# A change to a kernel

A Trainium2 kernel in Tile. Each change is traced through the code before it is run; then its result is given, and at the end why.

## The inputs

From the reference program:

~~~python
D_MODEL = 1024
BATCH = 1
SEQ = 128
DEPTH = 2
DEC_BATCH = 1
DEC_SEQ = 512
PAST_LEN = 128
N_GROUPS = 4
GROUP_W = D_MODEL // N_GROUPS
HEAD_DIM = 64
CONV_CH = GROUP_W
CONV_WIDTH = 3
SGU_W = GROUP_W
SGU_HEADS = SGU_W // HEAD_DIM
CHUNK = 128
MLA_HEADS = 4
MLA_NOPE = 64
MLA_ROPE = 32
MLA_V = GROUP_W // MLA_HEADS
MLA_Q_LORA = D_MODEL // 4
MLA_KV_LORA = D_MODEL // 8
SWA_HEADS = GROUP_W // HEAD_DIM
SWA_KV_HEADS = 2
SWA_GROUP = SWA_HEADS // SWA_KV_HEADS
SWA_WINDOW = 128
SWA_BLOCK = 128
Q_BLOCK = 128
MLP_HIDDEN = 4 * D_MODEL
GRID_W = 64
ROPE_THETA = 10000.0
EPS = 1e-6
N_MOD = 6
IN_COLS = 3 * CONV_CH + 2 * SGU_W + MLA_Q_LORA + MLA_KV_LORA + MLA_ROPE + (SWA_HEADS + 2 * SWA_KV_HEADS) * HEAD_DIM
MLA_SCALE = (MLA_NOPE + MLA_ROPE) ** -0.5
SWA_SCALE = HEAD_DIM ** -0.5
NEG_INF = -1e30
kernel_name = 'hybrid_flow_prefix_step'
~~~

The reference program's inputs, by name, type and shape:

~~~text
x_prompt: float32 [1, 128, 1024]
x_sample: float32 [1, 512, 1024]
cache_mla_ckv: float32 [1, 2, 128, 128]
cache_mla_kpe: float32 [1, 2, 128, 32]
cache_swa_k: float32 [1, 2, 128, 2, 64]
cache_swa_v: float32 [1, 2, 128, 2, 64]
c: float32 [1, 1024]
c_ctx: float32 [1024]
w_ada: float32 [2, 1024, 6144]
b_ada: float32 [2, 6144]
norm1: float32 [2, 1024]
norm2: float32 [2, 1024]
w_in: float32 [2, 1024, 2208]
conv_w: float32 [2, 3, 256]
sgu_norm: float32 [2, 256]
sgu_w: float32 [2, 4, 128, 128]
sgu_b: float32 [2, 4, 128]
mla_q_norm: float32 [2, 256]
mla_w_q_up: float32 [2, 256, 384]
mla_kv_norm: float32 [2, 128]
mla_w_kv_up: float32 [2, 128, 512]
swa_sink: float32 [2, 4]
w_out: float32 [2, 1024, 1024]
mlp_w1: float32 [2, 1024, 4096]
mlp_w2: float32 [2, 4096, 1024]
final_norm: float32 [1024]
~~~

## The kernel

This version passes the check below. Parts that the changes do not touch are left out, as marked.

~~~python
from contextlib import ExitStack
import numpy as np
import concourse.bass as bass
import concourse.tile as tile
from concourse import mybir
from concourse._compat import with_exitstack
from concourse.masks import make_identity
F32 = mybir.dt.float32
F32R = mybir.dt.float32r
BF16 = mybir.dt.bfloat16
AF = mybir.ActivationFunctionType
ALU = mybir.AluOpType
AX = mybir.AxisListType
PSUM = bass.MemoryType.PSUM
D = 1024
KT = 8
LAT = 512
CTX = 128
TOK = LAT + CTX
DEPTH = 2
HID = 4096
EPS = 1e-6
MLA_SCALE = 96 ** -0.5
SWA_SCALE = 0.125
GELU_C = 0.044715
K_FIRST = (0, 1, 2, 3, 6, 7, 4, 5)
NB = 4
C1 = ((1, 1),)
C2 = ((1, 1, 0), (1, 0, 0))
GELU_S = float(np.sqrt(2.0 / np.pi))
HALVES = ((0, 384), (384, 256))
REGIONS = (((0, 384, 0),), ((384, 128, 0), (512, 128, 1)))
U_SQ, U_SK, U_AC, U_AX, U_AB = 0, 2, 3, 5, 7
U_W1 = 9
U_W2 = 41
N_UNITS = 73
V_BADA, V_N1, V_N2, V_QN, V_CW, V_SB, V_END = 0, 48, 56, 64, 66, 72, 76
R_KV, R_SG, R_SINK, R_END = 0, 128, 384, 388
@with_exitstack
def step_kernel(ctx, tc, xT, wf, wt, wt3, wo1, wo2, wq, wkvs, wada, wnat, wnat2, vec, rows, fnorm, cvec, cache, kpec,
                masks, rope_s, rope_q, rope_k, o_y, o_ckv, o_kpe, o_k, o_v):
    nc = tc.nc
    const = ctx.enter_context(tc.tile_pool(name="const", bufs=1))
    lay = ctx.enter_context(tc.tile_pool(name="lay", bufs=1))
    pool_a = ctx.enter_context(tc.tile_pool(name="pa", bufs=12))
    pool_b = ctx.enter_context(tc.tile_pool(name="pb", bufs=6))
    pool_p = ctx.enter_context(tc.tile_pool(name="pp", bufs=5))
    pool_t = ctx.enter_context(tc.tile_pool(name="pt", bufs=3))
    rawp = ctx.enter_context(tc.tile_pool(name="raw", bufs=3))
    hlp = ctx.enter_context(tc.tile_pool(name="hl", bufs=4))
    t2 = ctx.enter_context(tc.tile_pool(name="t2", bufs=3))
    sm = ctx.enter_context(tc.tile_pool(name="sm", bufs=2))
    mm = ctx.enter_context(tc.tile_pool(name="mm", bufs=2, space=PSUM))
    fl = ctx.enter_context(tc.tile_pool(name="fl", bufs=2, space=PSUM))
    s2 = ctx.enter_context(tc.tile_pool(name="s2", bufs=2, space=PSUM))
    uid = [0]
    def nm(s):
        uid[0] += 1
        return f"{s}_{uid[0]}"
    turn = [0]
    def bank(s="bk", which=None):
        if which is None:
            which = turn[0]
            turn[0] ^= 1
        return (mm, fl)[which].tile([128, 512], F32, tag=("mm", "fl")[which], name=nm(s))
    def bank2(s="bk2"):
        return s2.tile([128, 2, 512], F32, tag="s2", name=nm(s))
    def ta(shape, s, dt=F32R):
        return pool_a.tile(shape, dt, tag="a", name=nm(s))
    def tb(shape, s, dt=F32R):
        return pool_b.tile(shape, dt, tag="b", name=nm(s))
    def tp(shape, s):
        return pool_p.tile(shape, F32, tag="p", name=nm(s))
    def tt(shape, s, dt=F32R):
        return pool_t.tile(shape, dt, tag="t", name=nm(s))
    def pair():
        return [ta([128, 2, TOK], "y") for _ in range(2)]
    def tmp2(shape, s):
        return t2.tile(shape, F32, tag="t2", name=nm(s))
    def f(ap):
        return ap.bitcast(F32)
    x = const.tile([128, KT, TOK], F32, name="x")
    cb = const.tile([128, 2, D], F32, name="cb")
    cs = const.tile([128, 2, KT], F32, name="cs")
    nc.sync.dma_start(out=cs, in_=cvec)
    vecs = []
    for l in range(DEPTH):
        vecs.append(const.tile([128, V_END], F32, name=f"vec{l}"))
    nc.sync.dma_start(out=vecs[0], in_=vec[0])
    for k in range(0, KT, 2):
        nc.scalar.dma_start(out=x[:, k:k + 2, :], in_=xT[:, k:k + 2, :])
    ident = const.tile([128, 128], F32, name="ident")
    make_identity(nc, ident)
    ones = const.tile([128, 1], F32, name="ones")
    nc.vector.memset(ones, 1.0)
    mhalf = const.tile([128, 8], F32, name="mhalf")
    nc.gpsimd.memset(mhalf, -0.5)
    fn = const.tile([128, KT], F32, name="fn")
    msk = const.tile([128, 768], BF16, name="msk")
    rq = const.tile([128, TOK], F32, name="rq")
    def late_consts():
        wide = tt([128, 768], "wide", F32)
        nc.sync.dma_start(out=wide, in_=masks)
        nc.vector.tensor_copy(msk, wide)
        nc.sync.dma_start(out=vecs[1], in_=vec[1])
        nc.sync.dma_start(out=rq, in_=rope_q)
        nc.sync.dma_start(out=fn, in_=fnorm)
    ce = const.tile([128, 2, KT], F32, name="ce")
    nc.scalar.activation(ce, cs, AF.Exp, scale=-1.0)
    nc.vector.tensor_scalar_add(ce, ce, 1.0)
    nc.vector.reciprocal(ce, ce)
    nc.vector.tensor_mul(cs, cs, ce)
    def broadcast_c():
        for g in range(2):
            for j in range(2):
                ps = bank("cb")
                for i in range(4):
                    k = 4 * j + i
                    nc.tensor.matmul(ps[:, 128 * i:128 * (i + 1)], lhsT=cs[:, g, k:k + 1].to_broadcast([128, 128]),
                                     rhs=ident, start=True, stop=True)
                nc.scalar.copy(cb[:, g, 512 * j:512 * (j + 1)], ps)
    modt = [const.tile([128, 2, 48], F32, name=f"mod{l}") for l in range(DEPTH)]
    mods = [[modt[l][:, g, :] for g in range(2)] for l in range(DEPTH)]
    gains = [[[const.tile([128, KT], F32, name=f"gain{l}{g}{n}") for n in range(2)] for g in range(2)]
             for l in range(DEPTH)]
    def ada_tile(l, ct, pool=None):
        raw = pool([128, D], "adaw", F32) if pool else rawp.tile([128, D], F32, tag="raw", name=nm("adaw"))
        nc.sync.dma_start(out=raw, in_=wada[l, ct])
        junk = bank2("junk").rearrange("p a b -> p (a b)")
        for g in range(2):
            nc.vector.tensor_tensor_reduce(
                out=raw if g else junk, in0=raw, in1=cb[:, g, :], op0=ALU.mult, op1=ALU.add, scale=1.0,
                scalar=vecs[l][:, V_BADA + ct:V_BADA + ct + 1], accum_out=mods[l][g][:, ct:ct + 1])
        v, k = divmod(ct, KT)
        if v in (1, 4):
            gain(l, v // 4, k, 1)
    def gain(l, n, k, w):
        base, c0 = (V_N1, V_N2)[n], (KT, 4 * KT)[n] + k
        for g in range(2):
            nc.vector.scalar_tensor_tensor(
                out=gains[l][g][n][:, k:k + w], in0=mods[l][g][:, c0:c0 + w], scalar=1.0,
                in1=vecs[l][:, base + k:base + k + w], op0=ALU.add, op1=ALU.mult)
    class AdaRows:
        def __init__(self, k0, nk):
            self.k0, self.nk = k0, nk
            self.ps = bank2("adar") if nk == 4 else bank("adar").rearrange("p (v n) -> p v n", v=2)
        def step(self, k, raw):
            w = 128 * self.nk
            for v in range(2):
                nc.tensor.matmul(self.ps[0:2, v, :], lhsT=cs[:, :, k], rhs=raw[:, w * v:w * v + w],
                                 start=(k == 0 and (v == 0 or self.nk == 4)),
                                 stop=(k == KT - 1 and (v == 1 or self.nk == 4)))
        def finish(self):
            k0, nk = self.k0, self.nk
            r = ta([128, 2, 128 * nk], "adas", F32)
            nc.scalar.copy(r[0:2], self.ps[0:2])
            pt = bank("adat")
            for v in range(2):
                for k in range(nk):
                    c0 = 2 * (nk * v + k)
                    nc.tensor.transpose(pt[:, c0:c0 + 2], r[0:2, v, 128 * k:128 * k + 128], ident[0:2, 0:2])
            for v in range(2):
                c0 = KT * v + k0
                nc.vector.tensor_tensor(
                    out=modt[0][:, :, c0:c0 + nk].rearrange("p g k -> p k g"),
                    in0=pt[:, 2 * nk * v:2 * nk * (v + 1)].rearrange("p (k g) -> p k g", g=2),
                    in1=vecs[0][:, V_BADA + c0:V_BADA + c0 + nk].unsqueeze(2).to_broadcast([128, nk, 2]), op=ALU.add)
            gain(0, 0, k0, nk)
    def ada_stream():
        for v in range(2, 6):
            for k in range(KT):
                yield 0, v * KT + k
        for ct in range(48):
            yield 1, ct
    ada_it = ada_stream()
    def ada_steps(n, pool=None):
        for _ in range(n):
            t = next(ada_it, None)
            if t is not None:
                ada_tile(*t, pool)
    def load_unit(src, n=1024, pool=False):
        raw = rawp.tile([128, 1024], F32, tag="raw", name=nm("raw"))
        nc.sync.dma_start(out=raw[:, :n], in_=src)
        hl = hlp.tile([128, 2, 1024], F32R, tag="hl", name=nm("hl"))
        nc.scalar.copy(hl[:, 0, :n], raw[:, :n])
        (nc.gpsimd if pool else nc.vector).tensor_sub(hl[:, 1, :n], raw[:, :n], f(hl[:, 0, :n]))
        return hl
    def transpose(out, src):
        nc.tensor.transpose(out, src, ident)
    def mm3(out, lhs, rhs, start, stop):
        nc.tensor.matmul(out, lhsT=lhs[0], rhs=rhs[0], start=start, stop=False)
        nc.tensor.matmul(out, lhsT=lhs[0], rhs=rhs[1], start=False, stop=False)
        nc.tensor.matmul(out, lhsT=lhs[1], rhs=rhs[0], start=False, stop=stop)
    def split(h_out, l_out, src):
        nc.scalar.copy(h_out, src)
        nc.vector.tensor_sub(l_out, src, f(h_out))
    class Norm:
        def __init__(self):
            self.rb = None
            self.s = tp([128, TOK], "ss")
        def add(self, k, t0, n, pool=False):
            if k == 0:
                nc.scalar.activation(self.s[:, t0:t0 + n], x[:, k, t0:t0 + n], AF.Square)
                return
            sq = tmp2([128, 384], "sq")
            nc.scalar.activation(sq[:, :n], x[:, k, t0:t0 + n], AF.Square)
            (nc.gpsimd if pool else nc.vector).tensor_add(self.s[:, t0:t0 + n], self.s[:, t0:t0 + n], sq[:, :n])
        def start(self):
            for k in range(KT):
                for t0, n in HALVES:
                    self.add(k, t0, n)
            self.rb = tp([128, TOK], "rbs")
            for half in range(2):
                rb = self.rstd(half)
                t0, n = HALVES[half]
                nc.scalar.copy(self.rb[:, t0:t0 + n], rb[:, :n])
        def rstd(self, half):
            t0, n = HALVES[half]
            nt = n // 128
            two = bank2("rb")
            rb, ps = two[:, 0, :], two[:, 1, :]
            for i in range(nt):
                nc.tensor.matmul(ps[:, i:i + 1], lhsT=self.s[:, t0 + 128 * i:t0 + 128 * (i + 1)],
                                 rhs=ones, start=True, stop=True)
            st = sm.tile([128, 2, 4], F32, tag="nst", name=nm("nst"))
            nc.vector.tensor_scalar(out=st[:, 0, :nt], in0=ps[:, :nt], scalar1=1.0 / D, scalar2=EPS,
                                    op0=ALU.mult, op1=ALU.add)
            nc.gpsimd.tensor_tensor(out=st[:, 1, :nt], in0=st[:, 0, :nt], in1=mhalf[:, :nt], op=ALU.pow)
            for i in range(nt):
                nc.tensor.matmul(rb[:, 128 * i:128 * (i + 1)],
                                 lhsT=st[:, 1, i:i + 1].to_broadcast([128, 128]), rhs=ident,
                                 start=True, stop=True)
            return rb
    def first_modulate():
        h = [ta([128, 2, TOK], "h") for _ in range(KT)]
        ar = AdaRows(0, 4)
        norm = Norm()
        broadcast_c()
        norm.start()
        for k in range(KT):
            raw = (tb if k % 2 == 0 or k >= 6 else tt)([128, D], "adan", F32)
            nc.sync.dma_start(out=raw, in_=wnat[k])
            ar.step(k, raw)
        ts = [None] * KT
        for i in range(3):
            two = ta([128, 2, TOK], "xr", F32)
            ts[2 * i], ts[2 * i + 1] = two[:, 0, :], two[:, 1, :]
        ts[6], ts[7] = tp([128, TOK], "xr"), tp([128, TOK], "xr")
        for k in range(KT):
            nc.vector.tensor_mul(ts[k], x[:, k, :], norm.rb)
        ar.finish()
        for k in (6, 7):
            ada_tile(0, k, tb)
            ada_tile(0, KT + k, tb)
        ar = AdaRows(4, 2)
        for k in range(0, KT, 2):
            raw = tb([128, 2, 512], "adan", F32)
            nc.sync.dma_start(out=raw, in_=wnat2[:, k:k + 2, :])
            for i in range(2):
                ar.step(k + i, raw[:, i, :])
        ar.finish()
        for k in K_FIRST:
            t = ts[k]
            for t0, n, g in ((0, LAT, 0), (LAT, CTX, 1)):
                nc.scalar.activation(t[:, t0:t0 + n], t[:, t0:t0 + n], AF.Identity,
                                     scale=gains[0][g][0][:, k:k + 1], bias=mods[0][g][:, k:k + 1])
            nc.scalar.copy(h[k][:, 0, :], t)
            nc.vector.tensor_sub(h[k][:, 1, :], t, f(h[k][:, 0, :]))
        late_consts()
        return h
    class Modulate:
        def __init__(self, norm, l, which):
            self.norm, self.l, self.which, self.sh = norm, l, which, (0, 24)[which]
            self.h, self.rb = [None] * KT, [None] * 2
        def step(self, half, k):
            if half == 0:
                self.h[k] = ta([128, 2, TOK], "h")
            if k == 0:
                self.rb[half] = self.norm.rstd(half)
            b0 = HALVES[half][0]
            t = tmp2([128, 384], "mt")
            for t0, n, g in REGIONS[half]:
                o = t0 - b0
                nc.vector.scalar_tensor_tensor(
                    out=t[:, o:o + n], in0=x[:, k, t0:t0 + n], scalar=gains[self.l][g][self.which][:, k:k + 1],
                    in1=self.rb[half][:, o:o + n], op0=ALU.mult, op1=ALU.mult)
            for t0, n, g in REGIONS[half]:
                o = t0 - b0
                shift = mods[self.l][g][:, self.sh + k:self.sh + k + 1]
                hh = self.h[k][:, 0, t0:t0 + n]
                nc.scalar.activation(hh, t[:, o:o + n], AF.Identity, bias=shift)
                nc.vector.scalar_tensor_tensor(
                    out=self.h[k][:, 1, t0:t0 + n], in0=t[:, o:o + n], scalar=shift,
                    in1=f(hh), op0=ALU.add, op1=ALU.subtract)
    class Final:
        def __init__(self, norm):
            self.norm, self.rb, self.h = norm, [None] * 2, None
        def step(self, half, k):
            t0, n = HALVES[half]
            if k == 0:
                self.rb[half] = self.norm.rstd(half)
            if k % 2 == 0:
                self.y = ta([128, 2, 384], "yo", F32)
            nc.vector.scalar_tensor_tensor(out=self.y[:, k % 2, :n], in0=x[:, k, t0:t0 + n], scalar=fn[:, k:k + 1],
                                           in1=self.rb[half][:, :n], op0=ALU.mult, op1=ALU.mult)
            if k % 2:
                (nc.sync if k % 4 == 1 else nc.scalar).dma_start(out=o_y[:, k - 1:k + 1, t0:t0 + n],
                                                                 in_=self.y[:, :, :n])
    def act(h, k, t0, n):
        return h[k][:, 0, t0:t0 + n], h[k][:, 1, t0:t0 + n]
    def gate_add(ps, m, half, l, gate, norm):
        b0 = HALVES[half][0]
        for t0, n, g in REGIONS[half]:
            nc.vector.scalar_tensor_tensor(
                out=x[:, m, t0:t0 + n], in0=ps[:, t0 - b0:t0 - b0 + n],
                scalar=mods[l][g][:, gate + m:gate + m + 1], in1=x[:, m, t0:t0 + n],
                op0=ALU.mult, op1=ALU.add)
        if norm is not None:
            norm.add(m, *HALVES[half], m < 6)
    def layer(l, h, next_norm, nxt):
        vl = vecs[l]
        row = lay.tile([128, R_END], F32, tag="row", name=nm("row"))
        nc.sync.dma_start(out=row, in_=rows[l].partition_broadcast(128))
        nsink = lay.tile([128, 4], F32, tag="nsink", name=nm("nsink"))
        nc.vector.tensor_scalar_mul(nsink, row[:, R_SINK:R_SINK + 4], -1.0)
        sink = row[:, R_SINK:R_SINK + 4]
        def tm_block(srcs, kn, cols, evac):
            seq = (0, 1, 3, 2) if l == 0 else (0, 1, 2, 3)
            us = {i: load_unit(srcs[i], kn * cols, l == 0) for i in seq}
            ks = [i * kn + k for i in seq for k in range(kn)]
            if l == 0:
                ada_steps(4, tt)
            for tiles in ((0, 1, 2), (3, 4)):
                if len(tiles) == 3:
                    pss = {t: bank("tm") for t in tiles}
                else:
                    two = bank2("tm")
                    pss = {t: two[:, i, :] for i, t in enumerate(tiles)}
                for i in seq:
                    u = us[i]
                    for t in tiles:
                        for k in range(kn):
                            kk = i * kn + k
                            mm3(pss[t][:, :cols], act(h, kk, 128 * t, 128),
                                (u[:, 0, k * cols:(k + 1) * cols], u[:, 1, k * cols:(k + 1) * cols]),
                                kk == ks[0], kk == ks[-1])
                for t in tiles:
                    evac(t, pss[t])
        st = lay.tile([128, 3, 8], F32, tag="st", name=nm("st"))
        rstd = lay.tile([128, 3, 8], F32, tag="rstd", name=nm("rstd"))
        def tm_rstd(kind, tiles, width, pre=1.0):
            a, b = tiles[0], tiles[-1] + 1
            nc.vector.tensor_scalar(out=st[:, kind, a:b], in0=st[:, kind, a:b], scalar1=pre / width,
                                    scalar2=EPS, op0=ALU.mult, op1=ALU.add)
            nc.gpsimd.tensor_tensor(out=rstd[:, kind, a:b], in0=st[:, kind, a:b], in1=mhalf[:, a:b], op=ALU.pow)
        def sumsq(kind, t, src):
            junk = tmp2([128, 256], "junk")
            nc.scalar.activation(junk[:, :src.shape[-1]], src, AF.Square, accum_out=st[:, kind, t:t + 1])
        cq = tb([128, 5, 256], "cq", F32)
        ckp = tb([128, 1280], "ckp", F32)
        ckv = ckp[:, 0:640].rearrange("p (t d) -> p t d", t=5)
        kp = ckp[:, 640:1280].rearrange("p (t d) -> p t d", t=5)
        def evac_q(t, ps):
            nc.scalar.copy(cq[:, t, :], ps[:, :256])
            sumsq(0, t, ps[:, :256])
            nc.scalar.copy(kp[:, t, 0:32], ps[:, 256:288])
            if t in (2, 4):
                tiles = (0, 1, 2) if t == 2 else (3, 4)
# ... lines 369 to 389 left out
        def gelu2(out, ps):
            a = tmp2([128, 256], "ga")
            nc.scalar.activation(a, ps, AF.Square)
            nc.vector.scalar_tensor_tensor(out=a, in0=a, scalar=1.0 / GELU_C, in1=ps, op0=ALU.add, op1=ALU.mult)
            nc.scalar.activation(a, a, AF.Tanh, scale=GELU_S * GELU_C)
            nc.vector.scalar_tensor_tensor(out=out, in0=a, scalar=1.0, in1=ps, op0=ALU.add, op1=ALU.mult)
# ... lines 396 to 410 left out
        vctx = lay.tile([128, 128], F32, tag="vctx", name=nm("vctx"))
# ... lines 412 to 448 left out
        def next_unit():
            while fillers and len(loaded) < 2:
                src = fillers.pop(0)
                loaded.append(load_unit(src, src.shape[-1]))
            return loaded.pop(0)
# ... lines 454 to 467 left out
        def run(gen):
            for _ in gen:
                pass
# ... lines 471 to 475 left out
        xc = lay.tile([128, 3, 128], F32, tag="xc", name=nm("xc"))
# ... lines 477 to 497 left out
        def sgu_fm():
            for c in range(2):
                for t0, n in HALVES:
                    ps = bank("sgut", 1)
                    for i in range(n // 128):
                        transpose(ps[:, 128 * i:128 * (i + 1)], u_t[:, t0 // 128 + i, 128 * c:128 * (c + 1)])
                    yield
                    nc.scalar.activation(y_sgu[c][:, 0, t0:t0 + n], ps[:, :n], AF.Copy, scale=0.5)
                    nc.vector.scalar_tensor_tensor(
                        out=y_sgu[c][:, 1, t0:t0 + n], in0=ps[:, :n], scalar=0.5,
                        in1=f(y_sgu[c][:, 0, t0:t0 + n]), op0=ALU.mult, op1=ALU.subtract)
        y_conv = pair()
        cbuf = [None] * 4
        def conv_c(c):
            pc = yield from fm_tile()
            t, y = tt([128, TOK], "ct", F32), tp([128, TOK], "cy")
            cbuf[2 * c], cbuf[2 * c + 1] = t, y
            for (t0, n), ps in zip(HALVES, pc):
                nc.scalar.copy(t[:, t0:t0 + n], ps[:, :n])
        def conv_x(c):
            t, y = cbuf[2 * c], cbuf[2 * c + 1]
            px = yield from fm_tile()
            for (t0, n), ps in zip(HALVES, px):
                nc.vector.tensor_mul(t[:, t0:t0 + n], t[:, t0:t0 + n], ps[:, :n])
            w = vl[:, V_CW + 3 * c:V_CW + 3 * c + 3]
            nc.scalar.activation(y, t, AF.Copy, scale=w[:, 1:2])
            for a, b in ((0, LAT), (LAT, TOK)):
                nc.vector.scalar_tensor_tensor(out=y[:, a + 1:b], in0=t[:, a:b - 1], scalar=w[:, 0:1],
                                               in1=y[:, a + 1:b], op0=ALU.mult, op1=ALU.add)
                nc.vector.scalar_tensor_tensor(out=y[:, a:b - 1], in0=t[:, a + 1:b], scalar=w[:, 2:3],
                                               in1=y[:, a:b - 1], op0=ALU.mult, op1=ALU.add)
        def conv_b(c):
            y = cbuf[2 * c + 1]
            pb = yield from fm_tile()
            for (t0, n), ps in zip(HALVES, pb):
                nc.vector.tensor_mul(y[:, t0:t0 + n], y[:, t0:t0 + n], ps[:, :n])
            split(y_conv[c][:, 0, :], y_conv[c][:, 1, :], y)
        y_swa = pair()
        RNG = ((0, 3), (0, 4), (1, 4), (2, 3))
        MSK = (384, 128, 128, 0)
        ORDER = ((0, 1, 2, 3), (2, 3, 4, 1))
        def finish(pv, dst, kt, r0, q0, n):
            yt = tmp2([128, 256], "yt")
            r = slice(r0, r0 + 64)
            nc.scalar.copy(yt[0:64, :n], pv[64:128, :n])
            nc.vector.tensor_add(yt[r, :n], pv[0:64, :n], yt[0:64, :n])
            split(dst[kt][r, 0, q0:q0 + n], dst[kt][r, 1, q0:q0 + n], yt[r, :n])
        PS, PTS = {}, {}
        def swa_front(i):
# ... lines 547 to 549 left out
            S = bank2("S")
            P = PS[i] = [tp([128, 512], "P") for _ in range(2)]
            a = sm.tile([128, 4, 2], F32, tag="as", name=nm("as"))
# ... lines 553 to 572 left out
        def swa_back(i):
            hq, hf = divmod(i, 2)
            n, g = divmod(hq, 2)
            P = PS.pop(i)
            PT = [tt([128, 2, 2, 256], "PT") for _ in range(2)]
# ... lines 578 to 600 left out
        def ctx_softmax(S, P, snk):
            a = sm.tile([128, 4, 4], F32, tag="ac", name=nm("ac"))
# ... lines 603 to 620 left out
        def ctx_transpose(P):
            ps = bank("ptc", 0)
            for i in range(4):
                transpose(ps[:, 128 * i:128 * i + 128], P[:, i, :])
            nc.scalar.copy(P.rearrange("p a b -> p (a b)"), ps)
        def swa_ctx_front():
            S2 = bank2("sc")
            S = [S2[:, i // 2, 128 * (i % 2):128 * (i % 2) + 128] for i in range(4)]
            for hq in range(4):
                n, g = divmod(hq, 2)
                r = slice(64 * n, 64 * n + 64)
                nc.tensor.matmul(S[hq], lhsT=xc[r, g, :], rhs=xc[r, 2, :], start=True, stop=True)
            P = PS["ctx"] = tt([128, 4, 128], "pc", F32)
            ctx_softmax(S, P, True)
            yield
        def swa_ctx_back():
            P = PS.pop("ctx")
            ctx_transpose(P)
            yield
            pv = bank("pvc", 0).rearrange("p (n q) -> p n q", n=4)
            for hq in range(4):
                n, g = divmod(hq, 2)
                nc.tensor.matmul(pv[64 * g:64 * g + 64, n, :], lhsT=vctx[:, 64 * n:64 * n + 64],
                                 rhs=P[:, hq, :], start=True, stop=True)
            for n in range(2):
                split(y_swa[n][:, 0, LAT:], y_swa[n][:, 1, LAT:], pv[:, n, :])
        def out_tile(m, half, parts, nrm):
            t0, n = HALVES[half]
            ps = bank("out", 1)
            for i, (k, u, c0) in enumerate(parts):
                mm3(ps[:, :n], (u[:, 0, c0:c0 + 128], u[:, 1, c0:c0 + 128]), act(ys, k, t0, n),
                    i == 0, i == len(parts) - 1)
            gate_add(ps, m, half, l, 16, nrm)
        def parts1(u):
            return [(k, u, 128 * k) for k in range(6)]
        def out1(m):
            parts = parts1(next_unit())
            out_tile(m, 0, parts, None)
            if m < NB:
                yield
                out_tile(m, 1, parts, None)
            if l == 0 and m < 3:
                ada_steps(1)
# ... lines 664 to 678 left out
        ckx = lay.tile([128, 2, 128], F32R, tag="ckx", name=nm("ckx"))
        kx = lay.tile([128, 4, 128], F32, tag="kx", name=nm("kx"))
        qx = lay.tile([128, 4, 128], F32, tag="qx", name=nm("qx"))
        vm = [ta([128, 5, 2, 2, 64], "vm") for _ in range(2)]
        vmx = lay.tile([128, 256], F32, tag="vmx", name=nm("vmx"))
        kk = [tb([128, 2, TOK], "kk") for _ in range(2)]
        NOPE = (slice(0, 64), slice(64, 128))
        ROPE = (slice(64, 128), slice(0, 64))
# ... lines 687 to 767 left out
        def mla_front(i):
            hd, hf = divmod(i, 2)
            ke, qq = kk[hd % 2], qqs[hd]
            P = PS[i] = [tp([128, TOK], "Pm") for _ in range(2)]
            a = sm.tile([128, 4, 2], F32, tag="as", name=nm("as"))
            for j in range(2):
                c = 2 * hf + j
                S = bank2("S")
# ... lines 776 to 785 left out
        def mla_back(i):
            hd, hf = divmod(i, 2)
            P = PS.pop(i)
            PT = [tt([128, 2, 2, 256], "PTm") for _ in range(3)]
            for b in range(3):
                ps = bank("pt", 0)
                nk = 2 if b < 2 else 1
                for i in range(nk):
                    kt = 2 * b + i
                    for j in range(2):
                        transpose(ps[:, 256 * i + 128 * j:256 * i + 128 * j + 128],
                                  P[j][:, 128 * kt:128 * kt + 128])
                split(PT[b][:, 0, 0:nk].rearrange("p a b -> p (a b)"),
                      PT[b][:, 1, 0:nk].rearrange("p a b -> p (a b)"), ps[:, :256 * nk])
                if b:
                    yield
            pv = bank("pv", 0)
            seq = [(s, kt) for kt in range(4) for s in range(2)] + [(1, 4), (0, 4)]
            for z, (s, kt) in enumerate(seq):
                v = vm[hd // 2][:, kt, hd % 2]
                lhs = v.rearrange("p s d -> p (s d)") if s == 0 else v[:, 0, :]
                nc.tensor.matmul(pv[0:128 if s == 0 else 64, 0:256], lhsT=lhs, rhs=PT[kt // 2][:, s, kt % 2, :],
                                 start=(z == 0), stop=(z == len(seq) - 1))
            finish(pv, y_mla, hd // 2, 64 * (hd % 2), 256 * hf, 256)
        def mla_ctx_front():
            S = bank2("sc")[:, 0, :].rearrange("p (h k) -> p h k", h=4)
            for hd in range(4):
                nc.tensor.matmul(S[:, hd, :], lhsT=qx[:, hd, :], rhs=kx[:, hd, :], start=True, stop=True)
            P = PS["ctx"] = tp([128, 4, 128], "pc")
            ctx_softmax(S, P, False)
            yield
        def mla_ctx_back():
            P = PS.pop("ctx")
            ctx_transpose(P)
            yield
            pv = bank("pvc", 0).rearrange("p (n q) -> p n q", n=4)
            for hd in range(4):
                r0 = 64 * (hd % 2)
                nc.tensor.matmul(pv[r0:r0 + 64, hd // 2, :], lhsT=vmx[:, 64 * hd:64 * hd + 64],
                                 rhs=P[:, hd, :], start=True, stop=True)
            for n in range(2):
                split(y_mla[n][:, 0, LAT:], y_mla[n][:, 1, LAT:], pv[:, n, :])
        qqs = [None] * 4
        def q_pair(pair):
            for i in range(2):
                qqs[2 * pair + i] = (tb if pair == 0 else ta)([128, 2, LAT], "qq")
            yield from mla_q(pair, qqs[2 * pair:2 * pair + 2])
        y_mla = []
        def side():
            yield from qk(1)
            yield
            for c in range(2):
                yield from conv_c(c)
                yield
                yield from conv_x(c)
                yield
                yield from conv_b(c)
                yield
        def pairs(fronts, backs, fill, counts):
            run(fronts[0])
            for i, back in enumerate(backs):
                if i + 1 < len(fronts):
                    run(fronts[i + 1])
                n = counts[i % len(counts)]
                for z in range(len(n)):
                    for _ in range(n[z]):
                        next(fill, None)
                    next(back, None)
                run(back)
        def load_up():
            up["kv"] = load_unit(wkvs[l, :, 0:512], 512)
            up["q"] = load_unit(wq[l])
        run(qk(2))
        run(qk(0))
# ... lines 860 to 865 left out
        for piece in (mla_ckv(), mla_cq(), mla_kpe(), mla_k(0), q_pair(0), mla_v()):
            run(piece)
        y_mla.extend(tb([128, 2, TOK], "ymla") for _ in range(2))
        ys = y_conv + y_sgu + y_swa + y_mla
        def side2():
            for m in range(8):
                yield from out1(m)
                yield
        def second():
            run(mla_k(1))
            run(q_pair(1))
            yield from mla_front(4)
        s_ = side2()
        pairs([mla_front(i) for i in range(4)] + [second(), mla_front(5), mla_ctx_front(), mla_front(6), mla_front(7)],
              [mla_back(i) for i in range(6)] + [mla_ctx_back(), mla_back(6), mla_back(7)], s_, C2)
        run(s_)
        norm2 = Norm()
        mod = Modulate(norm2, l, 1)
        uo = [load_unit(wo2[l, i]) for i in range(2)]
        def parts2(m):
            return [(6 + k, uo[m // 4], 512 * k + 128 * (m % 4)) for k in range(2)]
        def out2(m, half, parts):
            out_tile(m, half, parts, norm2)
        for m in range(8):
            out2(m, 0, parts2(m))
        for m in range(NB):
            out2(m, 1, parts2(m))
        done = 0
        for m in range(NB, 8):
            out2(m, 1, parts1(load_unit(wo1[l, m], 768)) + parts2(m))
            while m > NB and done * (7 - NB) < 6 * (m - NB):
                mod.step(0, done)
                done += 1
        mod.step(0, 6)
        mod.step(0, 7)
        h2 = mod.h
        def mlp1_tile(u, ui, half):
            t0, n = HALVES[half]
            ps = bank("w1")
            for k in range(KT):
                mm3(ps[:, :n], (u[:, 0, 128 * k:128 * (k + 1)], u[:, 1, 128 * k:128 * (k + 1)]),
                    act(h2, k, t0, n), k == 0, k == KT - 1)
            r, q = tp([128, 384], "rr")[:, :n], tp([128, 384], "rq")[:, :n]
            hh = ui[:, 0, t0:t0 + n]
            nc.scalar.activation(r, ps[:, :n], AF.Relu)
            nc.gpsimd.tensor_mul(q, r, r)
            nc.scalar.activation(hh, r, AF.Square)
            nc.vector.tensor_sub(ui[:, 1, t0:t0 + n], q, f(hh))
        def mlp1(j):
            ut = [(ta if j % 2 == 0 else tb)([128, 2, TOK], "u") for _ in range(4)]
            if j == 0:
                us = [load_unit(wf[l, U_W1 + i], pool=True) for i in range(4)]
                for half in range(2):
                    for i in range(4):
                        mlp1_tile(us[i], ut[i], half)
                        if half == 0 and i == 0:
                            for k in range(KT):
                                mod.step(1, k)
            else:
                for i in range(4):
                    u = load_unit(wf[l, U_W1 + 4 * j + i])
                    for half in range(2):
                        mlp1_tile(u, ut[i], half)
                    if l == 0:
                        ada_steps(2 if j == 1 else 1)
            return ut
        def mlp2_tile(ut, u, m, half, nrm):
            t0, n = HALVES[half]
            ps = bank("w2")
            for k in range(4):
                c0 = 256 * k + 128 * (m % 2)
                mm3(ps[:, :n], (u[:, 0, c0:c0 + 128], u[:, 1, c0:c0 + 128]), act(ut, k, t0, n), k == 0, k == 3)
            gate_add(ps, m, half, l, 40, nrm)
        def mlp2(j, ut):
            if j < 7:
                for i in range(4):
                    u = load_unit(wf[l, U_W2 + 4 * j + i])
                    for m in (2 * i, 2 * i + 1):
                        for half in range(2):
                            mlp2_tile(ut, u, m, half, None)
                    if l == 0:
                        ada_steps(1)
            else:
                us = [load_unit(wf[l, U_W2 + 4 * j + i]) for i in range(4)]
                for m in range(8):
                    mlp2_tile(ut, us[m // 2], m, 0, next_norm)
                for m in range(8):
                    mlp2_tile(ut, us[m // 2], m, 1, next_norm)
                    if m >= 2:
                        nxt.step(0, m - 2)
                for half, k in ((0, 6), (0, 7)) + tuple((1, k) for k in range(KT)):
                    nxt.step(half, k)
        prev = mlp1(0)
        for j in range(8):
            cur = prev
            if j < 7:
                prev = mlp1(j + 1)
            mlp2(j, cur)
    h = first_modulate()
    for l in range(DEPTH):
        norm = Norm()
        nxt = Modulate(norm, l + 1, 0) if l + 1 < DEPTH else Final(norm)
        layer(l, h, norm, nxt)
        h = nxt.h
def _rope(dim):
    rows = LAT // 64
    row = np.repeat(np.arange(rows, dtype=np.float32), 64)
    col = np.tile(np.arange(64, dtype=np.float32), rows)
    half = dim // 2
    inv = (np.float32(10000.0) ** (-np.arange(0, half, 2, dtype=np.float32) / np.float32(half))).astype(np.float32)
    ar, ac = row[:, None] * inv[None], col[:, None] * inv[None]
    ang = np.concatenate([ar, ar, ac, ac], axis=-1)
    sign = np.ones(dim, np.float32)
    q = dim // 4
    sign[0:q] = -1
    sign[2 * q:3 * q] = -1
    return np.cos(ang).astype(np.float32), (np.sin(ang) * sign).astype(np.float32)
def _fm(v):
    return np.swapaxes(v.reshape(v.shape[:-1] + (-1, 128)), -1, -2)
def _units(w, kts, cols):
    return w.reshape(kts, 128, cols).transpose(1, 0, 2).reshape(128, kts * cols)
def _pack(inp):
    c = np.ascontiguousarray
    a = {}
    xx = np.concatenate([inp["x_sample"][0], inp["x_prompt"][0]], axis=0)
    a["xT"] = c(xx.T.reshape(KT, 128, TOK).transpose(1, 0, 2))
    w_in = inp["w_in"]
    ab, ac, ax, u, v, cq, ckv, kpe, sq, sk, sv = np.split(
        w_in, np.cumsum([256, 256, 256, 256, 256, 256, 128, 32, 256, 128]), axis=-1)
    wf = np.empty((DEPTH, N_UNITS, 128, 1024), np.float32)
    wt = np.empty((DEPTH, 2, 4, 128, 768), np.float32)
    wt3 = np.empty((DEPTH, 4, 128, 576), np.float32)
# ... lines 998 to 1001 left out
    for l in range(DEPTH):
        s4 = sq[l].reshape(D, 2, 2, 64)
        for g in range(2):
            wf[l, U_SQ + g] = _units(s4[:, :, g, :].reshape(D, 128), KT, 128)
        wf[l, U_SK] = _units(sk[l], KT, 128)
        for i in range(2):
            s = slice(128 * i, 128 * i + 128)
            wf[l, U_AC + i] = _units(ac[l][:, s], KT, 128)
            wf[l, U_AX + i] = _units(ax[l][:, s], KT, 128)
            wf[l, U_AB + i] = _units(ab[l][:, s], KT, 128)
        w = inp["w_out"][l]
        w = np.concatenate([w[0:512], w[768:1024], w[512:768]])
# ... lines 1014 to 1023 left out
        b0 = np.concatenate([u[l], ckv[l]], axis=-1)
# ... lines 1025 to 1041 left out
    wa = inp["w_ada"][0].reshape(KT, 128, 6, D)
# ... lines 1043 to 1056 left out
    a["kpec"] = c(np.tile(inp["cache_mla_kpe"][0].transpose(0, 2, 1), (1, 4, 1)))
# ... lines 1058 to 1060 left out
    prev = np.where(j >= i, 0, big).astype(np.float32)
# ... lines 1062 to 1074 left out
_ORDER = ["xT", "wf", "wt", "wt3", "wo1", "wo2", "wq", "wkvs", "wada", "wnat", "wnat2", "vec", "rows", "fnorm", "cvec", "cache", "kpec",
          "masks", "rope_s", "rope_q", "rope_k"]
_OUTS = [(128, KT, TOK), (DEPTH, 128, 128), (DEPTH, 128, 32), (DEPTH, 128, 128), (DEPTH, 128, 128)]
def kernel(**inputs):
# ... lines 1079 to 1083 left out
    for name in _ORDER:
        arr = packed[name]
        arrays[f"in_{name}"] = arr
        args.append(nc.dram_tensor(f"in_{name}", arr.shape, mybir.dt.from_np(arr.dtype), kind="ExternalInput").ap())
    for i, shape in enumerate(_OUTS):
        args.append(nc.dram_tensor(f"out_{i}", shape, F32, kind="ExternalOutput").ap())
# ... lines 1090 to 1098 left out
~~~

## The check

Each version is built for the chip and then run in the instruction-level simulator with its race detector on. The run must end, and the outputs must be finite and agree with the reference within bounds. A version can fail by a data race, a semaphore race, a deadlock, NaN or inf, wrong values, a read of memory that it has not written, or a refusal by the build. The simulator fills memory that was never written with NaN and refuses most reads of bytes that still belong to an earlier tile. Tile gives a tile its slot at its first write; tiles of one tag take their slots in the order in which the code first writes them, while other ready work may be reordered; a deadlock over slots is found when the kernel is built. The race detector takes semaphore waits and drains, with what follows from them, as order. Queue order serves between TensorE's matmuls and transposes, except in the row-tile case below; on another engine it does not order a compute instruction's write after an earlier compute instruction's read, whatever the distance. It also counts as data races, when nothing orders them, two engines on one PSUM bank and 32-partition quadrant, reads included; two matmuls from different row tiles of one tiling mode into one bank and quadrant; and two Pool instructions in which different Q7 cores both read or both write the same 16 partitions, the cores being counted from each operand's start partition. A wait on an engine's compute instruction covers its earlier compute instructions. Most reads of SBUF or PSUM bytes last written under another tensor's name are refused, padding included.

## Change 1, to the kernel above

~~~diff
--- before.py
+++ after.py
@@ -24,11 +24,13 @@
 SWA_SCALE = 0.125
 GELU_C = 0.044715
 K_FIRST = (0, 1, 2, 3, 6, 7, 4, 5)
+K_PAIRS = (0, 4, 1, 5, 2, 6, 3, 7)
 NB = 4
 C1 = ((1, 1),)
 C2 = ((1, 1, 0), (1, 0, 0))
 GELU_S = float(np.sqrt(2.0 / np.pi))
 HALVES = ((0, 384), (384, 256))
+HT = TOK // 2
 REGIONS = (((0, 384, 0),), ((384, 128, 0), (512, 128, 1)))
 U_SQ, U_SK, U_AC, U_AX, U_AB = 0, 2, 3, 5, 7
 U_W1 = 9
@@ -41,11 +43,9 @@
                 masks, rope_s, rope_q, rope_k, o_y, o_ckv, o_kpe, o_k, o_v):
     nc = tc.nc
     const = ctx.enter_context(tc.tile_pool(name="const", bufs=1))
-    lay = ctx.enter_context(tc.tile_pool(name="lay", bufs=1))
     pool_a = ctx.enter_context(tc.tile_pool(name="pa", bufs=12))
     pool_b = ctx.enter_context(tc.tile_pool(name="pb", bufs=6))
     pool_p = ctx.enter_context(tc.tile_pool(name="pp", bufs=5))
-    pool_t = ctx.enter_context(tc.tile_pool(name="pt", bufs=3))
     rawp = ctx.enter_context(tc.tile_pool(name="raw", bufs=3))
     hlp = ctx.enter_context(tc.tile_pool(name="hl", bufs=4))
     t2 = ctx.enter_context(tc.tile_pool(name="t2", bufs=3))
@@ -53,6 +53,14 @@
     mm = ctx.enter_context(tc.tile_pool(name="mm", bufs=2, space=PSUM))
     fl = ctx.enter_context(tc.tile_pool(name="fl", bufs=2, space=PSUM))
     s2 = ctx.enter_context(tc.tile_pool(name="s2", bufs=2, space=PSUM))
+    phase = {}
+    def open_phase(name, **pools):
+        phase["stack"] = ExitStack()
+        for key, bufs in pools.items():
+            phase[key] = phase["stack"].enter_context(
+                tc.tile_pool(name=f"{key}_{name}", bufs=bufs, reuse_waits="tile"))
+    def close_phase():
+        phase.pop("stack").close()
     uid = [0]
     def nm(s):
         uid[0] += 1
@@ -72,7 +80,7 @@
     def tp(shape, s):
         return pool_p.tile(shape, F32, tag="p", name=nm(s))
     def tt(shape, s, dt=F32R):
-        return pool_t.tile(shape, dt, tag="t", name=nm(s))
+        return phase["pt"].tile(shape, dt, tag="t", name=nm(s))
     def pair():
         return [ta([128, 2, TOK], "y") for _ in range(2)]
     def tmp2(shape, s):
@@ -96,14 +104,8 @@
     mhalf = const.tile([128, 8], F32, name="mhalf")
     nc.gpsimd.memset(mhalf, -0.5)
     fn = const.tile([128, KT], F32, name="fn")
-    msk = const.tile([128, 768], BF16, name="msk")
-    rq = const.tile([128, TOK], F32, name="rq")
     def late_consts():
-        wide = tt([128, 768], "wide", F32)
-        nc.sync.dma_start(out=wide, in_=masks)
-        nc.vector.tensor_copy(msk, wide)
         nc.sync.dma_start(out=vecs[1], in_=vec[1])
-        nc.sync.dma_start(out=rq, in_=rope_q)
         nc.sync.dma_start(out=fn, in_=fnorm)
     ce = const.tile([128, 2, KT], F32, name="ce")
     nc.scalar.activation(ce, cs, AF.Exp, scale=-1.0)
@@ -126,7 +128,10 @@
     def ada_tile(l, ct, pool=None):
         raw = pool([128, D], "adaw", F32) if pool else rawp.tile([128, D], F32, tag="raw", name=nm("adaw"))
         nc.sync.dma_start(out=raw, in_=wada[l, ct])
-        junk = bank2("junk").rearrange("p a b -> p (a b)")
+        if "me" in phase:
+            junk = phase["me"].tile([128, D], BF16, tag="junk", bufs=1, name=nm("junk"))
+        else:
+            junk = bank2("junk").rearrange("p a b -> p (a b)")
         for g in range(2):
             nc.vector.tensor_tensor_reduce(
                 out=raw if g else junk, in0=raw, in1=cb[:, g, :], op0=ALU.mult, op1=ALU.add, scale=1.0,
@@ -187,10 +192,10 @@
         return hl
     def transpose(out, src):
         nc.tensor.transpose(out, src, ident)
-    def mm3(out, lhs, rhs, start, stop):
-        nc.tensor.matmul(out, lhsT=lhs[0], rhs=rhs[0], start=start, stop=False)
-        nc.tensor.matmul(out, lhsT=lhs[0], rhs=rhs[1], start=False, stop=False)
-        nc.tensor.matmul(out, lhsT=lhs[1], rhs=rhs[0], start=False, stop=stop)
+    def mm3(out, lhs, rhs, start, stop, more=False):
+        nc.tensor.matmul(out, lhsT=lhs[0], rhs=rhs[0], start=start, stop=False, skip_group_check=more)
+        nc.tensor.matmul(out, lhsT=lhs[0], rhs=rhs[1], start=False, stop=False, skip_group_check=more)
+        nc.tensor.matmul(out, lhsT=lhs[1], rhs=rhs[0], start=False, stop=stop, skip_group_check=more)
     def split(h_out, l_out, src):
         nc.scalar.copy(h_out, src)
         nc.vector.tensor_sub(l_out, src, f(h_out))
@@ -306,6 +311,50 @@
             if k % 2:
                 (nc.sync if k % 4 == 1 else nc.scalar).dma_start(out=o_y[:, k - 1:k + 1, t0:t0 + n],
                                                                  in_=self.y[:, :, :n])
+    class Blocks:
+        def __init__(self, norm, l):
+            self.norm, self.l, self.rb = norm, l, [None] * 2
+            self.hf = [None] * 4
+            self.op = {}
+        def make(self, op):
+            get = tb if op == "b22" else ta
+            two = [get([128, 2, 2, HT], "h" + op) for _ in range(2)]
+            self.op[op] = [two[s // 2][:, s % 2] for s in range(4)]
+        def put(self, op, s, src, pool=False):
+            o = self.op[op][s]
+            nc.scalar.copy(o[:, 0, :], src)
+            (nc.gpsimd if pool else nc.vector).tensor_sub(o[:, 1, :], src, f(o[:, 0, :]))
+        def step(self, half, k):
+            if k == 0:
+                self.rb[half] = self.norm.rstd(half)
+                for op in (("b11", "b21") if half == 0 else ("t2", "t3", "t1", "t4", "b22")):
+                    self.make(op)
+            z, s = divmod(k, 4)
+            if half == 0 and z == 0:
+                self.hf[s] = tb([128, 2, TOK], "hf", F32)
+            hf = self.hf[s]
+            b0 = HALVES[half][0]
+            for t0, n, g in REGIONS[half]:
+                nc.vector.scalar_tensor_tensor(
+                    out=hf[:, z, t0:t0 + n], in0=x[:, k, t0:t0 + n], scalar=gains[self.l][g][1][:, k:k + 1],
+                    in1=self.rb[half][:, t0 - b0:t0 - b0 + n], op0=ALU.mult, op1=ALU.mult)
+            for t0, n, g in REGIONS[half]:
+                nc.scalar.activation(hf[:, z, t0:t0 + n], hf[:, z, t0:t0 + n], AF.Identity,
+                                     bias=mods[self.l][g][:, 24 + k:25 + k])
+            if half == 0:
+                self.put(("b11", "b21")[z], s, hf[:, z, :HT])
+            elif z == 1:
+                b11, b12, b21, b22 = hf[:, 0, :HT], hf[:, 0, HT:], hf[:, 1, :HT], hf[:, 1, HT:]
+                t3, t2_ = tmp2([128, HT], "t3"), tmp2([128, HT], "t2")
+                nc.gpsimd.tensor_sub(t3, b12, b22)
+                nc.vector.tensor_sub(b12, b11, b12)
+                nc.vector.tensor_add(t2_, b22, b12)
+                self.put("t2", s, t2_)
+                self.put("t3", s, t3, True)
+                self.put("t1", s, b12)
+                nc.gpsimd.tensor_sub(b21, b21, t2_)
+                self.put("t4", s, b21, True)
+                self.put("b22", s, b22)
     def act(h, k, t0, n):
         return h[k][:, 0, t0:t0 + n], h[k][:, 1, t0:t0 + n]
     def gate_add(ps, m, half, l, gate, norm):
@@ -319,6 +368,13 @@
             norm.add(m, *HALVES[half], m < 6)
     def layer(l, h, next_norm, nxt):
         vl = vecs[l]
+        lay = phase["lay"]
+        wide = tt([128, 768], "wide", F32)
+        nc.sync.dma_start(out=wide, in_=masks)
+        msk = lay.tile([128, 768], BF16, tag="msk", name=nm("msk"))
+        nc.vector.tensor_copy(msk, wide)
+        rq = lay.tile([128, TOK], F32, tag="rq", name=nm("rq"))
+        nc.sync.dma_start(out=rq, in_=rope_q)
         row = lay.tile([128, R_END], F32, tag="row", name=nm("row"))
         nc.sync.dma_start(out=row, in_=rows[l].partition_broadcast(128))
         nsink = lay.tile([128, 4], F32, tag="nsink", name=nm("nsink"))
@@ -880,7 +936,7 @@
               [mla_back(i) for i in range(6)] + [mla_ctx_back(), mla_back(6), mla_back(7)], s_, C2)
         run(s_)
         norm2 = Norm()
-        mod = Modulate(norm2, l, 1)
+        mod = Blocks(norm2, l)
         uo = [load_unit(wo2[l, i]) for i in range(2)]
         def parts2(m):
             return [(6 + k, uo[m // 4], 512 * k + 128 * (m % 4)) for k in range(2)]
@@ -894,41 +950,99 @@
         for m in range(NB, 8):
             out2(m, 1, parts1(load_unit(wo1[l, m], 768)) + parts2(m))
             while m > NB and done * (7 - NB) < 6 * (m - NB):
-                mod.step(0, done)
+                mod.step(0, K_PAIRS[done])
                 done += 1
-        mod.step(0, 6)
-        mod.step(0, 7)
-        h2 = mod.h
-        def mlp1_tile(u, ui, half):
-            t0, n = HALVES[half]
-            ps = bank("w1")
-            for k in range(KT):
-                mm3(ps[:, :n], (u[:, 0, 128 * k:128 * (k + 1)], u[:, 1, 128 * k:128 * (k + 1)]),
-                    act(h2, k, t0, n), k == 0, k == KT - 1)
-            r, q = tp([128, 384], "rr")[:, :n], tp([128, 384], "rq")[:, :n]
-            hh = ui[:, 0, t0:t0 + n]
-            nc.scalar.activation(r, ps[:, :n], AF.Relu)
-            nc.gpsimd.tensor_mul(q, r, r)
-            nc.scalar.activation(hh, r, AF.Square)
-            nc.vector.tensor_sub(ui[:, 1, t0:t0 + n], q, f(hh))
-        def mlp1(j):
-            ut = [(ta if j % 2 == 0 else tb)([128, 2, TOK], "u") for _ in range(4)]
-            if j == 0:
-                us = [load_unit(wf[l, U_W1 + i], pool=True) for i in range(4)]
-                for half in range(2):
-                    for i in range(4):
-                        mlp1_tile(us[i], ut[i], half)
-                        if half == 0 and i == 0:
-                            for k in range(KT):
-                                mod.step(1, k)
-            else:
-                for i in range(4):
-                    u = load_unit(wf[l, U_W1 + 4 * j + i])
-                    for half in range(2):
-                        mlp1_tile(u, ut[i], half)
-                    if l == 0:
-                        ada_steps(2 if j == 1 else 1)
-            return ut
+        mod.step(0, K_PAIRS[6])
+        mod.step(0, K_PAIRS[7])
+        close_phase()
+        open_phase(f"mlp{l}", me=1)
+        me = phase["me"]
+        class Pair:
+            def __init__(self, p):
+                self.p = p
+                pool = (lambda: me.tile([128, 2, TOK], F32R, tag="u", bufs=2, name=nm("u"))) if p % 3 == 0 \
+                    else (lambda: tb([128, 2, TOK], "u"))
+                self.u = [pool(), pool()]
+                self.r, self.q = [None] * 2, [None] * 2
+            def load(self):
+                self.raw = []
+                for i in range(2):
+                    raw = rawp.tile([128, 2, 512], F32, tag="raw", name=nm("raw"))
+                    nc.sync.dma_start(out=raw, in_=wf[l, U_W1 + 2 * self.p + i].rearrange("p (a b) -> p a b", a=2))
+                    self.raw.append(raw)
+            def hl(self, src, n=2, pool=False):
+                t = hlp.tile([128, 2, 2, 512], F32R, tag="hl", name=nm("hl"))
+                nc.scalar.copy(t[:, 0, :n], src)
+                (nc.gpsimd if pool else nc.vector).tensor_sub(t[:, 1, :n], src, f(t[:, 0, :n]))
+                return t
+            def w1(self):
+                self.wa = self.hl(self.raw[0])
+            def w2(self):
+                r1, r2 = self.raw
+                s23 = me.tile([128, 2, 512], F32, tag="s", bufs=3, name=nm("s"))
+                s14 = me.tile([128, 2, 512], F32, tag="s", bufs=3, name=nm("s"))
+                nc.gpsimd.tensor_add(s14[:, 0], r2[:, 0], r2[:, 1])
+                nc.gpsimd.tensor_add(s23[:, 0], r1[:, 0], s14[:, 0])
+                nc.gpsimd.tensor_add(s23[:, 1], r1[:, 0], r2[:, 0])
+                nc.gpsimd.tensor_add(s14[:, 1], r1[:, 1], s23[:, 0])
+                self.ws23 = self.hl(s23)
+                self.ws14 = self.hl(s14)
+                self.w22 = self.hl(r2[:, 1:2], 1, True)
+            def mul(self, ps, w, i, op, start):
+                for s in range(4):
+                    c = slice(128 * s, 128 * s + 128)
+                    b = mod.op[op][s]
+                    mm3(ps, (w[:, 0, i, c], w[:, 1, i, c]), (b[:, 0, :], b[:, 1, :]), start and s == 0, s == 3,
+                        not start)
+            def first(self):
+                self.a = bank("qa")[:, :HT]
+                self.mul(self.a, self.wa, 0, "b11", True)
+                self.q1 = me.tile([128, HT], F32, tag="q1", bufs=1, name=nm("q1")) \
+                    if self.p != 1 else tmp2([128, HT], "q1")
+                nc.scalar.copy(self.q1, self.a)
+            def second(self):
+                self.mul(self.a, self.wa, 1, "b21", False)
+                self.r[0] = tp([128, TOK], "rr")
+                nc.scalar.activation(self.r[0][:, :HT], self.a, AF.Relu)
+            def square(self, i):
+                r, u = self.r[i], self.u[i]
+                q = tp([128, TOK], "rq")
+                nc.gpsimd.tensor_mul(q, r, r)
+                nc.scalar.activation(u[:, 0, :], r, AF.Square)
+                nc.vector.tensor_sub(u[:, 1, :], q, f(u[:, 0, :]))
+            def rest(self, second):
+                bv = bank("qb")[:, :HT]
+                cd = bank2("qcd")
+                c, d = cd[:, 0, :HT], cd[:, 1, :HT]
+                self.mul(bv, self.ws23, 0, "t2", True)
+                v, w = tmp2([128, HT], "V"), tmp2([128, HT], "W")
+                nc.vector.tensor_sub(v, bv, self.q1)
+                self.mul(c, self.ws23, 1, "t3", True)
+                nc.vector.tensor_add(w, c, v)
+                if second:
+                    self.second()
+                self.mul(d, self.ws14, 0, "t1", True)
+                r0, r1 = self.r[0], tp([128, TOK], "rr")
+                self.r[1] = r1
+                nc.vector.tensor_sub(r1[:, HT:], w, d)
+                self.mul(c, self.w22, 0, "t4", False)
+                nc.vector.tensor_add(r1[:, :HT], c, v)
+                nc.scalar.activation(r1, r1, AF.Relu)
+                self.square(1)
+                self.mul(d, self.ws14, 1, "b22", False)
+                nc.vector.tensor_sub(r0[:, HT:], d, v)
+                nc.scalar.activation(r0[:, HT:], r0[:, HT:], AF.Relu)
+                self.square(0)
+        def full(p):
+            x_ = Pair(p)
+            x_.load()
+            x_.w1()
+            x_.w2()
+            x_.first()
+            x_.rest(True)
+            if l == 0:
+                ada_steps(4 if p == 2 else 2)
+            return x_.u
         def mlp2_tile(ut, u, m, half, nrm):
             t0, n = HALVES[half]
             ps = bank("w2")
@@ -955,14 +1069,35 @@
                         nxt.step(0, m - 2)
                 for half, k in ((0, 6), (0, 7)) + tuple((1, k) for k in range(KT)):
                     nxt.step(half, k)
-        prev = mlp1(0)
+        us = []
+        head = [Pair(p) for p in range(2)]
+        for x_ in head:
+            x_.load()
+            x_.w1()
+            x_.first()
+            x_.second()
+            x_.w2()
+            if x_.p == 0:
+                for k in K_PAIRS:
+                    mod.step(1, k)
+        for x_ in head:
+            x_.rest(False)
+            us += x_.u
+            if l == 0:
+                ada_steps(2)
         for j in range(8):
-            cur = prev
             if j < 7:
-                prev = mlp1(j + 1)
-            mlp2(j, cur)
+                us += full(2 * j + 2)
+            mlp2(j, us[4 * j:4 * j + 4])
+            if j < 7:
+                us += full(2 * j + 3)
+        close_phase()
+        del phase["me"]
+    open_phase("mix0", lay=1, pt=3)
     h = first_modulate()
     for l in range(DEPTH):
+        if l:
+            open_phase(f"mix{l}", lay=1, pt=3)
         norm = Norm()
         nxt = Modulate(norm, l + 1, 0) if l + 1 < DEPTH else Final(norm)
         layer(l, h, norm, nxt)
~~~

### Trace

1. Diff, in order.
 - `K_PAIRS`, `HT` = 320: new constants.
 - Pools `lay` and `pt` leave the function scope; `open_phase`/`close_phase` make them per phase (`lay=1, pt=3`), with `me=1` for the MLP.
 - `tt` uses `phase["pt"]`.
 - `msk`, `rq` move from `const` to `lay`, written in each layer.
 - `ada_tile`: junk is a BF16 `me` tile when that phase is open.
 - `mm3`: `skip_group_check=more`.
 - `Blocks` replaces `Modulate` for the MLP: tags `b` (hf, b22), `a` (b11, b21, t1 to t4), `t2`.
 - `Pair`, `full`: a seven-product 2x2 block product in place of `mlp1`; tags `raw`, `hl`, `s`, `q1`, `u`, `b`, `p`, `t2`, banks mm/fl/s2.
 - Driver loops: head pairs 0 and 1, then `full`.

2. SBUF space. In a mixing phase `msk` (1536 B) and `rq` (2560 B) leave `const` and enter `lay`, so that total is unchanged. In the MLP phase, `me` holds u 2 x 5120, s 3 x 4096, q1 1280 and junk 2048: 25856 B. It replaces pt, 3 x 4096 = 12288, and lay. The printed lay tiles are row 1552, nsink 16, st and rstd 192, vctx 512, xc 1536, ckx 1024, kx and qx 4096, vmx 1024, together 9952, plus 4096 moved in: 26336 B with pt. The new phase is the smaller. Slot sizes hold: hf and `[2,2,320]` are 5120 B, hl `[2,2,512]` 8192 B, `[128,320]` 1280 B in a 1536 B t2 slot.

3. Phase lifetime. Is any lay or pt tile used after `close_phase()`? The code after it uses `x`, `mods`, `vecs`, `mod`, `nxt` and pools a, b, p, raw, hl, t2, sm. `ada_steps` there passes no pool, so `tt` is not called. `first_modulate` calls `tt` after `open_phase("mix0", ...)`. `msk` and `rq` are written early in `layer`, before any helper inside it reads them; their readers are among the left-out lines (swa_front, mla_q).

4. `Blocks`, half 0. Order 0,4,1,5,2,6,3,7. k=0: z=0, s=0; hf[0] columns 0..383 are written and `put("b11", 0, hf[:, 0, :HT])` reads 0..319. k=4: z=1, same hf, b21[0]. k=7 last: hf[3], b21[3]. Every read lies inside what was written. Shift `24 + k` and `gains[..][1]` match the old `Modulate(norm2, l, 1)`.

5. Half 1. `make` runs at k=0, first in `K_PAIRS`. REGIONS[1] fills columns 384..639. At z=1 both z rows are complete: t3 = b12-b22, then b12 becomes b11-b12 (t1), t2 = b22+t1, b21 becomes b21-t2 (t4). The in-place write of b12 follows the Pool read of it in code; both name the hf tile, and Tile tracks that dependence across engines. b11 and b21 had already been split in half 0.

6. Algebra. From `w2`: s14[0]=A21+A22, s23[0]=A11+A21+A22, s23[1]=A11+A21, s14[1]=A12+s23[0]. v = s23[0]·t2 − A11·b11. w = v + (A11+A21)(b12−b22) = A21·b11 + A22(b11−b12+b22). w − (A21+A22)(b11−b12) = A21·b12 + A22·b22, which is C22. c + v adds A22·t4 to w: A21·b11 + A22·b21, C21. d − v gives A11·b12 + A12·b22, C12. C11 is the `a` bank. r0 = [C11|C12] is hidden tile 2p and r1 = [C21|C22] is tile 2p+1, so `us[4*j:4*j+4]` matches the old order. The old unit layout, eight 128-column k blocks, agrees with the `a=2, b=512` view.

7. PSUM accumulation. `a`, `c` and `d` are read between two groups, then continue with `start=False`. The Trainium skill's page on PSUM says a matmul without `first_mm` adds where the bit is set, and engine reads do not alter bits. c and d occupy separate 2 KiB banks of the s2 tile, and `a` shares its bank with nothing, so no other `start` clears them. The read between (`scalar.copy(self.q1, self.a)`, `tensor_add(w, c, v)`) precedes the second write in code, and the bank dependence orders it.

8. Operands. Every Vector op has at most one PSUM input; those on the product banks are (bv, q1), (c, v), (w, d), (d, v). Pool ops touch only hf, tmp2, raw, s, hl, r and q, all SBUF. The PSUM page forbids Pool there, and none appears. `w22` writes only `[:, :, :1]`; `mul(c, self.w22, 0, ...)` reads only index 0.

9. Tag a (12). At half 0: ys has 6 in `a`, b11 and b21 add 4: 10. At half 1 ys is finished with: 4 + 8 = 12, exactly full, held until `full(15)`. The next `ta` is in `nxt.step` inside `mlp2(7)`, coded after `full(15)`. Closes.

10. Tag b (6). y_mla 2 + hf 4 = 6. b22's first tile comes after y_mla is done, 5; the second at s=2, when hf[0] and hf[1] are free. MLP: b22 2 plus u. Pairs 1 and 2 both in `b` give 6; mlp2(0) frees 1, full(3) takes `me`, full(4) joins 2, mlp2(1) frees 2, full(5) joins 4. The last trip, pairs 14 and 15, puts one in `b` and one in `me`. At any moment three consecutive pairs at most are live, one of them in `me`.

11. Tag hl (4). Can the head lock up? First writes: wa0, ws23_0, ws14_0, w22_0, wa1, ws23_1, ws14_1, w22_1. wa1 takes wa0's slot, ws23_1 takes wa1's. ws14_1 then finds four live tiles, three of pair 0 and ws23_1; pair 0's end in `rest(False)`, coded later. That work does not depend on ws14_1: it needs t-blocks, banks, V0 and W0 (t2 order: q1_1, V0, W0, three slots), and p tiles r0_0, r0_1, r1, q, q (five). None queues behind an hl write, so it is ready work that may go ahead and free the slot. Tag s needs its third and fourth tiles after pair 0's hl copies; raw holds pair 1's two. No cycle.

12. q1 (one buffer) is freed by the `tensor_sub(v, bv, self.q1)` of the previous pair that took it, for `full(2)` pair 0, since pair 1's q1 is a t2 tile.

13. Modulation tiles. Before mlp2(0) the old code took 8 steps in mlp1(1); now 2+2 in the head and 4 in full(2): 8. Over the whole MLP, 4+4+26+28 = 62 against 60, so gate 40 and layer 1 are ready no later. The BF16 junk is an elementwise output never read; the sum goes to the fp32 `accum_out`.

14. Weighing. No fault is found. The riskiest new place is the over-full hl tag in the head; the independence of `x_.rest(False)` of pair 0 from pair 1's `w2` closes it. Smaller risks are the BF16 junk under a builder check and extra rounding from the block sums, though high and low halves are both kept. The forecast is a pass.

Verdict before the run: it passes the check (chance of passing: 77 in 100).

### Result

The version passed the check. It also gave the right result on a Trainium2 chip.

## Why change 1 passed

A near version read memory that it had not written, or went out of bounds:

~~~text
RuntimeError: Attempt to read data for sbuf tensor mod0_114 (id: 16) accessed memory that's uninitialized
~~~

From that version to this one:

~~~diff
--- before.py
+++ after.py
@@ -1042,5 +1042,5 @@
             x_.rest(True)
             if l == 0:
-                ada_steps(2)
+                ada_steps(4 if p == 2 else 2)
             return x_.u
         def mlp2_tile(ut, u, m, half, nrm):
@@ -1084,4 +1084,6 @@
             x_.rest(False)
             us += x_.u
+            if l == 0:
+                ada_steps(2)
         for j in range(8):
             if j < 7:
~~~

The easiest place to break is the supply of modulation columns. `mlp2(0)` calls `gate_add(ps, m, half, l, 40, nrm)`, which reads layer 0 columns 40 to 47 of `mod0`. Only `ada_tile` writes them, as the last eight of the 32 layer 0 entries of `ada_stream`.

`Blocks` already needs shift columns 24 to 31 and gains from 32 to 39, so at least 24 entries must precede it; the exact number rests on left-out lines. This version issues 2 + 2 in the head and 4 in `full(2)`. That is 8, as many as the removed `mlp1(1)` gave, and all 32 are done before `mlp2(0)`.

The near version drops the head steps and issues 2 in `full(2)`. With 24 before, columns 40 and 41 are ready, the first `ada_steps(1)` inside `mlp2(0)` adds 42, and `m = 3` reads column 43 unwritten. The message names only `mod0_114`, so that read is likely, not stated. No wait can help, because the writer comes later in the code.

The deciding rule comes from the code and the message: a column must be written before the line that reads it.

The trace in hindsight. Step 13 decided it: 2+2 and 4 make 8 steps before `mlp2(0)`, and 62 against 60 overall, both of which recount correctly. Its "ready no later" compares with the kernel before the change and needs no absolute count, because the diff leaves the steps before the MLP as they were.

Step 8 says "Pool ops touch only hf, tmp2, raw, s, hl, r and q"; `self.put("t3", s, t3, True)` and the `t4` call also write operand tiles of tag `a`, still SBUF. Step 11 says "Tag s needs its third and fourth tiles after pair 0's hl copies"; with `bufs=3` the third takes an unused slot and only the fourth waits.

The result settles the hl, BF16 junk and rounding doubts.

To carry over. When a loop that also paces a background producer is replaced, count the producer's steps before each first consumer, here 8 before `mlp2(0)`, and not only the total.
